# A change to a kernel

A Trainium2 kernel in raw Bass. Each change is traced through the code before it is run; then its result is given, and at the end why.

## The inputs

From the reference program:

~~~python
D_MODEL = 1024
BATCH = 1
SEQ = 512
DEPTH = 1
N_MIXERS = 4
QBLOCK = 128
NORM_EPS = 1e-6
NEG_BIG = -1e30
F32 = jnp.float32
DA_HEADS = 8
DA_HEAD_DIM = 64
DA_IN_WIDTH = 3 * DA_HEADS * 2 * DA_HEAD_DIM
NSA_HEADS = 16
NSA_KV_GROUPS = 2
NSA_HEAD_DIM = 64
NSA_QBLOCK = 64
CMP_BLOCK = 32
CMP_STRIDE = 16
CMP_HIDDEN = 256
SEL_BLOCK = 64
N_SELECT = 8
WINDOW = 512
NSA_IN_WIDTH = NSA_HEADS * NSA_HEAD_DIM + 6 * NSA_KV_GROUPS * NSA_HEAD_DIM + 3 * NSA_HEADS
GDN_HEADS = 8
GDN_HEAD_DIM = 128
GDN_CHUNK = 64
GDN_IN_WIDTH = 4 * GDN_HEADS * GDN_HEAD_DIM + 2 * GDN_HEADS
CONV_WIDTH = 4
LRU_WIDTH = D_MODEL
LRU_BLOCKS = 4
LRU_C = 8.0
N_GROUPS = 4
EXPERTS_PER_GROUP = 4
N_EXPERTS = N_GROUPS * EXPERTS_PER_GROUP
TOP_K_IN_GROUP = 2
D_EXPERT = 512
CTX_LEN = 256
GRID_W = 64
F_WIDTH = D_MODEL // 2
F_GROUPS = 4
F_GROUP_DIM = F_WIDTH // F_GROUPS
HEAD_DIM = 64
NA_WIDTH = D_MODEL - F_WIDTH
NA_HEADS = NA_WIDTH // HEAD_DIM
MIX_WIDTH = F_WIDTH + NA_WIDTH
WIN_ROWS_MAX = 8
def setup_inputs(seed=0):
    out = dict(first_inputs(seed))
    for name, value in second_inputs(seed + 1).items():
        if name != "x":
            out[name + "_2"] = value
    return out
def setup_inputs(seed=0):
    import zlib
    import numpy as np
    out = dict(_drawn_inputs(seed))
    spreads = {}
    factors = {'norm_ffn': 2.993,
     'da_q_norm': 4.668,
     'da_k_norm': 3.983,
     'da_lambda_q1': 2.874,
     'da_lambda_k2': 7.724,
     'da_subln': 3.412,
     'moe_b_group': 4.564,
     'moe_b_router': 8.0,
     'ctx_2': 2.855,
     'norm_g_2': 7.559,
     'b_ada_2': 3.702,
     'q_norm_g_2': 8.0,
     'k_norm_g_2': 8.0,
     'rel_bias_2': 40.174}
    for name, (base, spread) in spreads.items():
        noise = np.random.default_rng([zlib.crc32(name.encode()), seed]).standard_normal(out[name].shape)
        drawn = base * np.exp(spread * noise) if base else spread * noise
        out[name] = jnp.asarray(drawn.astype(out[name].dtype))
    for name, factor in factors.items():
        out[name] = (out[name] * factor).astype(out[name].dtype)
    return out
~~~

## The kernel

This version passes the check below. Parts that the changes do not touch are left out, as marked.

~~~python
from contextlib import ExitStack
import numpy as np
import concourse.bass as bass
from concourse import mybir
ALU = mybir.AluOpType
ACT = mybir.ActivationFunctionType
AX = mybir.AxisListType
F32 = mybir.dt.float32
I32 = mybir.dt.int32
U32 = mybir.dt.uint32
P = 128
SEQ, D = 512, 1024
TT = SEQ // P
KD = D // P
LAST = SEQ - P
EPS = 1e-6
HEADS, DH = 8, 64
CH = 512
QK_CHUNKS = 4
LAMBDA_INIT = 0.2
BIG = 1e30
GROUPS, PER_GROUP = 4, 4
# ... lines 23 to 33 stand in the diff
CT = CTX // P
GRID = 64
ROWS_G = SEQ // GRID
H2 = 8
W2 = 512
QC, KC = 16, 32
KEY_COL = [0, 8, 24, 32]
# ... lines 41 to 46 left out
W_IN, W_OUT, W_MOE = 0, (6, 9), 10
# ... lines 48 to 60 left out
def attention_steps(i):
    first, second = 2 * i, 2 * i + 1
    turned, rest = divmod(first - 12, HEADS)
    turned = turned if 0 <= turned < TT - 1 and rest == 0 else None
    todo = []
# ... lines 66 to 96 left out
def tail_steps(s):
    todo = []
    for name, at in (("o_raw0", 5), ("o_raw1", 9), ("o_mean", 10), ("o_norm", 11), ("x_add0", 19), ("x_add1", 23)):
        t, rest = divmod(s - at, HEADS)
        if 0 <= t < TT and rest == 0 and (name != "o_norm" or t == TT - 1):
            todo.append((name, t))
    if s == HEADS * TT + 3:
        todo.append(("ctx", 0))
    if HEADS * TT + 7 <= s < HEADS * TT + 11:
        todo.append(("cxT", s - HEADS * TT - 7))
    if s == HEADS * TT + 6:
        todo.append(("norm2_first", 0))
    if s == HEADS * TT + 8:
        todo.append(("norm2", 0))
    if HEADS * TT + 11 <= s < HEADS * TT + 15:
        todo.append(("xT2", s - HEADS * TT - 11))
    return todo
# ... lines 114 to 146 stand in the diff
SEVEN = ("q1", "k0", "k1"), ("v", "q", "u", "ng", "fg")
HALF = SEQ // 2
PRODUCTS = [("A11", "B11"), ("A12", "B21"), ("S2", "T2"), ("S1", "T1"), ("S3", "T3"), ("S4", "B22"), ("A22", "T4")]
# ... lines 150 to 169 left out
def mixer_steps(i):
    first, second = 2 * i, 2 * i + 1
    c = i // 2 - 1 if i >= 2 and i % 2 == 0 else None
    todo = []
# ... lines 174 to 194 left out
def build(nc, ctx, A, out):
    def sb(name, shape, dt=F32):
        return ctx.enter_context(nc.sbuf_tensor(name, shape, dt))
    def sem(name):
        return ctx.enter_context(nc.semaphore(name))
# ... lines 200 to 202 left out
    buf_c = sb("buf_c", [P, 4096])
    buf_d = sb("buf_d", [P, 4096])
    ring = sb("ring", [P, SLOTS, 4096])
    s_buf = sb("s_buf", [P, 2, 2, 512])
# ... lines 207 to 211 left out
    ones = sb("ones", [P, P])
# ... lines 213 to 237 left out
    r_a = sb("r_a", [P, TT, EXPERTS])
    r_b = sb("r_b", [P, TT, 4])
    r_c = sb("r_c", [P, TT, 4])
# ... lines 241 to 247 stand in the diff
    full_tiles = sb("full_tiles", [P, 4, EXPERTS])
    weight = sb("weight", [P, 2, TT])
    row_f = sb("row_f", [P, 2, TT])
    iota16 = sb("iota16", [P, 16])
    prio = sb("prio", [P, 4])
    row_i = sb("row_i", [P, 2, TT], I32)
    tok_i = sb("tok_i", [P, TT], I32)
    spill_i = sb("spill_i", [P, SPILL + 1], I32)
    place_f = sb("place_f", [P, 2, TT])
# ... lines 257 to 269 left out
    zeros = s_buf[:, 1, 1, P:2 * P]
# ... lines 271 to 273 left out
    slots_iota = s_buf[:, 1, 0, 0:P]
    sub_from = s_buf[:, 1, 0, P:P + SUB_SETS]
# ... lines 276 to 282 stand in the diff
    xs = buf_a[:, :].rearrange("p (t d) -> p t d", t=TT)
    v = xs
# ... lines 285 to 296 left out
    hid = buf_c[:, 3072:4096].rearrange("p (b f) -> p b f", b=2)
# ... lines 298 to 340 left out
    full = {c: [sem(f"{c}_full{i}") for i in range(2)] for c in ("sc", "tp", "mm")}
    free = {c: [sem(f"{c}_free{i}") for i in range(2)] for c in ("sc", "tp", "mm")}
    bufs = {"sc": SC, "tp": TP, "mm": MM}
    turn = {}
    count = {"sc": 0, "tp": 0, "mm": 0}
    def book(c, *key):
        turn[(c, *key)] = count[c]
        count[c] += 1
# ... lines 349 to 355 left out
        if place in ADA_ROWS_BEHIND:
# ... lines 357 to 396 left out
    for name, m in moe_steps():
        if name in ("gate", "up"):
            book("mm", name, m)
        elif name == "hid":
# ... lines 401 to 406 stand in the diff
        book("sc", "last", t)
    for i, item in enumerate(PROJ2):
# ... lines 409 to 413 left out
                book("tp", "x3T", 2 * x3_tile_in(*item) + b)
        book("mm", *item)
        if i >= 1 and PROJ2[i - 1] in QK2:
            book("tp", "qkT2", QK2.index(PROJ2[i - 1]))
# ... lines 418 to 446 left out
    def buf(c, n):
        return bufs[c][n % 2]
# ... lines 449 to 461 left out
    def claim(eng, c, n, more=0):
        if n >= 2:
            eng.wait_ge(free[c][n % 2], more + n // 2)
    def filled(eng, c, n, more=0):
        eng.wait_ge(full[c][n % 2], more + (n // 2 + 1))
    def drained(eng, c, n, more=0):
        eng.wait_ge(free[c][n % 2], more + (n // 2 + 1))
    def fill(ins, c, n):
        ins.then_inc(full[c][n % 2], 1)
    def drain(ins, c, n):
        ins.then_inc(free[c][n % 2], 1)
# ... lines 473 to 493 left out
    xs2_ready = sem("xs2_ready")
    w_rt_ready = sem("w_rt_ready")
# ... lines 496 to 501 stand in the diff
    x_first = [sem(f"x_first{j}") for j in range(4)]
    iota_ready = sem("iota_ready")
    pick_ready = sem("pick_ready")
    xg_ready = [sem(f"xg_ready{b}") for b in range(2)]
    y_stored = [sem(f"y_stored{b}") for b in range(2)]
# ... lines 507 to 513 left out
    spill_ready = sem("spill_ready")
# ... lines 515 to 548 left out
    def spill_count(eng):
        eng.wait_ge(spill_ready, 1)
# ... lines 551 to 553 left out
    def _(sp):
        def load(i, src, k=KD):
            dst = ring[:, i % SLOTS, :].rearrange("p (k n) -> p k n", k=k)
            sp.dma_start(dst, src).then_inc(w_landed[i % SLOTS], 16)
# ... lines 558 to 585 left out
        with nc.allow_non_contiguous_dma(reason="small vectors laid along partitions"):
# ... lines 587 to 593 left out
            sp.dma_start(b_rt[:, GROUPS:20], A["moe_b_router"].broadcast_to([P, EXPERTS])).then_inc(late_loaded, 16)
# ... lines 595 to 599 left out
        load(W_IN + 5, w_in[:, :, 5 * CH:6 * CH])
# ... lines 601 to 607 left out
        for c in range(2):
            load(W_OUT[c], w_out[:, :, c * CH:(c + 1) * CH])
        def matrix(m, e):
            name = ("moe_w_gate", "moe_w_up", "moe_w_down")[m]
# ... lines 612 to 618 stand in the diff
                filled(sp, "mm", turn["mm", ("gate", "up")[m], n])
        filled(sp, "tp", turn["tp", "ada_rows", ADA_CHUNKS - 1])
# ... lines 621 to 627 stand in the diff
                filled(sp, "sc", turn["sc", "scores", TT * HEADS - 1])
                for t in range(CT):
                    sp.dma_start(cx[:, t, :], A["ctx_2"][0, t * P:(t + 1) * P, :]).then_inc(ctx_loaded[t], 16)
# ... lines 631 to 641 left out
                filled(sp, "sc", turn["sc", "cv"])
            elif i in (2, 5):
# ... lines 644 to 650 stand in the diff
                with sp.If(spills > o):
                    e = sp.value_load(spill_i[0:1, bass.ds(o, 1)], min_val=0, max_val=EXPERTS - 1)
                    for m, (k, dst) in enumerate(((KD, ring[:, 1, :]), (KD, ring[:, 2, :]), (FC, ring[:, 1, :]))):
# ... lines 654 to 657 left out
                        sp.dma_start(dst.rearrange("p (k n) -> p k n", k=k), matrix(m, e)).then_inc(spill_w, 16)
        def load2(name, src, k=KD, n=512):
            i, _ = slot_of[name]
            sp.dma_start(ring[:, i, 0:k * n].rearrange("p (k n) -> p k n", k=k), src).then_inc(w_landed[i], 16)
# ... lines 662 to 671 stand in the diff
                else:
                    sp.wait_ge(product_done[1], 7 * (c - 3))
            load2(name, w_in2[:, :, PARTS[name] * W2:(PARTS[name] + 1) * W2])
            if name == "f_in":
                filled(sp, "sc", turn["sc", "down", SETS - 1])
# ... lines 677 to 711 left out
    def _(pe):
        mm, transpose = nc.tensor.matmul, nc.tensor.transpose
# ... lines 714 to 754 left out
        def seven_products(f, j):
            what = SEVEN[f][j]
            w = w_half(what)
            for step, (left, right) in enumerate(PRODUCTS, 1):
                before, b_step = divmod(7 * j + step - 1 - 6, 7)
                if before >= 0 and b_step == 0:
                    pe.wait_ge(p1_copied[f], before + 1)
                elif before >= 0:
                    pe.wait_ge(sum_done[f], 7 * before + SUMS_BEHIND[b_step])
# ... lines 764 to 793 left out
        for i in (0, 1, 2, 3, 16, 17):
# ... lines 795 to 818 left out
            if i == 2:
                pe.wait_ge(diag_ready, 1)
                mm(bank(0, 0, 6), ones[:], part["c11"], start=True, stop=True).then_inc(rstd_row_ready, 1)
            work_behind("unit", i)
        for s in range(ATTENTION_STEPS):
            for name, m in attention_steps(s):
# ... lines 825 to 836 left out
                elif name == "scores":
# ... lines 838 to 844 left out
                    for c in range(2):
                        rows = slice(c * DH, (c + 1) * DH)
# ... lines 847 to 934 left out
        for c in range(2):
            n = turn["mm", "g_x", c]
            claim(pe, "mm", n)
            fill(mm(buf("mm", n), ones[:], o_sb[:, c * 512:(c + 1) * 512], start=True, stop=True), "mm", n)
        cv_products(0, 4)
        n = turn["mm", "places"]
        claim(pe, "mm", n)
        pe.wait_ge(sel_ready, 1)
        pe.wait_ge(pool_consts, 3)
        for i in range(TT + 1):
            last = mm(buf("mm", n)[:, 0:(TT + 1) * 16], tri[:] if i == 0 else ones[:],
                      sel_pad[:, TT - i:2 * TT + 1 - i, :], start=(i == 0), stop=(i == TT))
        fill(last, "mm", n)
        cv_products(4, 8)
        n = turn["mm", "ids"]
# ... lines 950 to 956 stand in the diff
        def gate_or_up(m, s):
            n = turn["mm", ("gate", "up")[m], s]
            claim(pe, "mm", n)
            pe.wait_ge(x_ready, s + 1)
            tiles = [moe_tile(s, j) for j in range(4)]
            x_part = xsT[:, s % 4, :].rearrange("p (j k n) -> p j k n", j=4, k=KD)
            for q, r in (tiles[0], tiles[3]):
                landed(moe_load(q, m, r))
            for k in range(KD):
                for j, (q, r) in enumerate(tiles):
                    rows = slice(SUB * j, SUB * (j + 1))
                    last = mm(buf("mm", n)[rows, :], x_part[:, j, k, :], slot(moe_load(q, m, r))[:, k, :],
                              start=(k == 0), stop=(k == KD - 1))
            fill(last, "mm", n)
        def hid_transposes(s):
            drained(pe, "mm", turn["mm", "up", s])
# ... lines 973 to 975 left out
        def down(s):
            n = turn["sc", "down", s]
            claim(pe, "sc", n)
            drained(pe, "tp", turn["tp", "hid", s])
            tiles = [moe_tile(s, j) for j in range(4)]
            for q, r in (tiles[0], tiles[3]):
                landed(moe_load(q, 2, r))
            for m in range(2):
                for f in range(FC):
                    for j, (q, r) in enumerate(tiles):
                        rows = slice(SUB * j, SUB * (j + 1))
                        last = mm(buf("sc", n)[rows, m, :], hidT[:, s % 3, f * P + SUB * j:f * P + SUB * (j + 1)],
                                  slot(moe_load(q, 2, r), FC)[:, f, m * CH:(m + 1) * CH],
                                  start=(f == 0), stop=(f == FC - 1))
            fill(last, "sc", n)
        for name, s in moe_steps():
            if name == "gate":
                gate_or_up(0, s)
            elif name == "up":
                gate_or_up(1, s)
            elif name == "hid":
# ... lines 997 to 1002 stand in the diff
                for i in range(2 * TT):
                    c, t = i % 2, i // 2
                    pe.wait_ge(last_ready, i + 1)
                    last = mm(buf("mm", n)[:, t * P:(t + 1) * P], slot_pick[:, c * TT + t, :], ident[:],
                              start=(c == 0), stop=(c == 1))
                fill(last, "mm", n)
        spills = spill_count(pe)
        with pe.If(spills > 0):
            for s in (SETS - 2, SETS - 1):
                drained(pe, "tp", turn["tp", "hid", s])
                drained(pe, "sc", turn["sc", "down", s])
# ... lines 1014 to 1050 left out
        def last_rows(t):
            n = turn["sc", "last", t]
            claim(pe, "sc", n)
            if t == 0:
                drained(pe, "mm", turn["mm", "last_T"])
                drained(pe, "sc", turn["sc", "down", SETS - 1])
# ... lines 1057 to 1125 left out
        for s in range(MIXER_STEPS):
            for name, m in mixer_steps(s):
                c, g = divmod(m, 4)
                if name == "scores":
# ... lines 1130 to 1133 left out
                    for hh in range(2):
                        rows = slice(hh * DH, (hh + 1) * DH)
# ... lines 1136 to 1219 left out
    def _(act):
        S = nc.scalar
# ... lines 1222 to 1373 left out
        def y_copy(s):
# ... lines 1375 to 1379 left out
            if s >= 2:
                act.wait_ge(y_stored[s % 2], 16 * (s // 2))
            drain(S.copy(y_sb[:, s % 2, :].rearrange("p (m n) -> p m n", m=2), buf("sc", n)), "sc", n)
            drained(act, "sc", n)
            act.dma_start(y_d[s * P:(s + 1) * P, :], y_sb[:, s % 2, :]).then_inc(y_stored[s % 2], 16)
        for name, s in moe_steps():
            if name == "gate":
                n = turn["mm", "gate", s]
                filled(act, "mm", n)
                if s >= PASSES:
                    drained(act, "mm", turn["mm", "up", s - PASSES])
                ins = S.activation(sg[:, s % 3, :], buf("mm", n), ACT.Silu)
                drain(ins, "mm", n)
            elif name == "hid":
                n = turn["tp", "hid", s]
                filled(act, "tp", n)
                drain(S.copy(hidT[:, s % 3, :], buf("tp", n)), "tp", n)
            elif name == "down":
                y_copy(s)
            elif name == "last_T":
                n = turn["mm", "last_T"]
                filled(act, "mm", n)
# ... lines 1402 to 1408 stand in the diff
                with act.If(spills > o):
                    act.wait_ge(spill_pe, 4 * o + 3)
# ... lines 1411 to 1417 left out
                    act.dma_start(y_d[bass.ds(o * P + SETS * P, P), :], y_sb[:, 0, :]).then_inc(spill_y, 16)
# ... lines 1419 to 1474 left out
        def silu(n, dst, src):
            th, ch = Q_BLOCKS[n]
            rows = dst[:, 2 * ch:2 * ch + 2, th * HALF:(th + 1) * HALF]
            S.activation(rows, src.rearrange("p (f n) -> p f n", f=2), ACT.Silu).then_inc(gate_done, 1)
# ... lines 1479 to 1541 left out
    def _(dve):
        V = nc.vector
        links = [0]
        def link(ins):
            links[0] += 1
            ins.then_inc(dve_done, 1)
            dve.wait_ge(dve_done, links[0])
# ... lines 1549 to 1563 left out
        def ada_out(c):
# ... lines 1565 to 1574 left out
            if c < 4:
                dst = (mod_sh if c < 2 else mod_g)[:, :, cols]
                ins = V.tensor_tensor(dst, turned[:, :, 0:2].rearrange("p k b -> p b k"),
                                      added.unsqueeze(1).to_broadcast([P, 2, 4]), ALU.add)
            else:
                ins = V.tensor_tensor(gate_col[:, cols], turned[:, :, 0], added, ALU.add)
# ... lines 1581 to 1585 left out
        def first_lambda():
            dve.wait_ge(late_loaded, 10 * 16)
            link(V.tensor_tensor(lam_pr[:], lam_in[:, 0:2, :], lam_in[:, 2:4, :], ALU.mult))
            V.tensor_reduce(lam[:, 0:2], lam_pr[:], AX.X, ALU.add).then_inc(lam_sum, 1)
# ... lines 1590 to 1656 left out
        def scale_rows(t):
            filled(dve, "mm", turn["mm", "proj", t])
            dve.wait_ge(rstd_row_ready, 1)
            rows = hT[:, :, t * P:(t + 1) * P]
# ... lines 1661 to 1690 left out
        for j in range(3):
            at = 4 * j + 4
# ... lines 1693 to 1726 left out
        V.scalar_tensor_tensor(out=mod_g[:], in0=mod_g[:], scalar=1.0, in1=norm_g[:].unsqueeze(1).to_broadcast([P, 2, KD]),
                               op0=ALU.add, op1=ALU.mult).then_inc(mod_ready, 1)
# ... lines 1729 to 1736 left out
        V.tensor_tensor(w_rt[:], w_rt[:], gain2[:].unsqueeze(2).to_broadcast([P, KD, 20]), ALU.mult).then_inc(w_rt_ready, 1)
# ... lines 1738 to 1752 left out
        for s in range(ATTENTION_STEPS):
            for name, m in attention_steps(s):
# ... lines 1755 to 1763 left out
                        last = V.tensor_tensor_reduce(out=s_buf[:, b, c, 0:w], in0=buf("sc", n)[:, c, 0:w],
                                                      in1=dist[:, 512 - w:512], scale=-2.0 ** -(h + 1), scalar=3.0e38,
                                                      op0=ALU.add, op1=ALU.min, accum_out=nmx[:, b, c:c + 1])
                    drain(last, "sc", n)
                elif name == "pd":
# ... lines 1769 to 1775 left out
                    V.scalar_tensor_tensor(out=pd[:, b, 0:w], in0=s_buf[:, b, 1, 0:w], scalar=ratio[:, b, 1:2],
                                           in1=s_buf[:, b, 0, 0:w], op0=ALU.mult, op1=ALU.add).then_inc(pd_ready, 1)
# ... lines 1778 to 1801 left out
                    drain(V.tensor_tensor(xt, xt, buf("mm", n), ALU.add), "mm", n)
# ... lines 1803 to 1811 left out
                elif name == "norm2":
# ... lines 1813 to 1815 left out
                    V.tensor_tensor(gate_diag, ident[:].unsqueeze(1).to_broadcast([P, KD, P]),
                                    gate_col[:].unsqueeze(2).to_broadcast([P, KD, P]), ALU.mult).then_inc(gate_ready, 1)
# ... lines 1818 to 1820 left out
                    drain(V.tensor_copy(xT2[:, 2 * m + 1, 0:LAST], buf("tp", n)[:, 0:LAST]), "tp", n)
# ... lines 1822 to 1824 left out
        drain(V.tensor_copy(xT2[:, 4:8, LAST:SEQ], buf("tp", n).rearrange("p (k n) -> p k n", k=4)), "tp", n)
# ... lines 1826 to 1829 left out
        drain(V.tensor_tensor(logit[:], buf("mm", n)[:, 0:TT * 20].rearrange("p (t e) -> p t e", t=TT),
                              b_rt[:].unsqueeze(1).to_broadcast([P, TT, 20]), ALU.add), "mm", n)
# ... lines 1832 to 1840 left out
        V.tensor_tensor(g_exp[:], groups, wide(r_m[:, 0, :], GROUPS), ALU.subtract).then_inc(ge_in, 1)
# ... lines 1842 to 1847 left out
        V.tensor_tensor(in_group[:], in_group[:], wide(r_m[:, 1, :], PER_GROUP), ALU.subtract).then_inc(ge_in, 1)
# ... lines 1849 to 1851 left out
        link(V.scalar_tensor_tensor(out=in_group[:], in0=e_pick[:, 0], scalar=-4.0, in1=in_group[:],
                                    op0=ALU.mult, op1=ALU.add))
        link(V.tensor_reduce(r_m[:, 2, :], in_group[:], AX.X, ALU.max))
        first_of_max(e_pick[:, 1], in_group[:], r_m[:, 2, :])
        for c in range(2):
            last = V.tensor_tensor(picks[:, c].rearrange("p t (g e) -> p t g e", g=GROUPS),
                                   g_pick[:].unsqueeze(3).to_broadcast([P, TT, GROUPS, PER_GROUP]),
                                   e_pick[:, c].unsqueeze(2).to_broadcast([P, TT, GROUPS, PER_GROUP]), ALU.mult)
        link(last)
        V.tensor_tensor(sel[:], picks[:, 0], picks[:, 1], ALU.add).then_inc(sel_ready, 1)
        link(V.tensor_reduce(r_m[:, 3, :], g_exp[:], AX.X, ALU.add))
# ... lines 1863 to 1868 left out
        filled(dve, "mm", n)
        drain(V.tensor_copy(place, buf("mm", n)[:, 0:(TT + 1) * 16].rearrange("p (t e) -> p t e", e=16)), "mm", n)
# ... lines 1871 to 1877 stand in the diff
        dve.wait_ge(iota_ready, 1)
# ... lines 1879 to 1886 stand in the diff
            V.tensor_scalar(slot_pick[:, i, :].rearrange("p (q n) -> p q n", q=4),
                            slots_iota[:, 0:SUB].unsqueeze(1).to_broadcast([P, 4, SUB]), slot_f[:, i:i + 1],
# ... lines 1889 to 1923 stand in the diff
                c, t = i % 2, i // 2
                j = c * TT + t
                V.tensor_scalar(slot_pick[:, j, :], slots_iota, slot_f[:, j:j + 1], weight[:, c, t:t + 1],
                                ALU.is_equal, ALU.mult).then_inc(last_ready, 1)
        def x_turn(s):
            if s == 0:
                for j in range(4):
# ... lines 1931 to 1934 left out
                    last = V.tensor_tensor(part, part, gain2[:].unsqueeze(2).to_broadcast([P, KD, SUB]), ALU.mult)
# ... lines 1936 to 1939 left out
            if s >= 4:
                filled(dve, "mm", turn["mm", "up", s - 4])
# ... lines 1942 to 1944 left out
            V.tensor_tensor(part, part, gain2[:].unsqueeze(1).unsqueeze(3).to_broadcast([P, 4, KD, SUB]),
                            ALU.mult).then_inc(x_ready, 1)
        def by_row(ap):
            return ap.rearrange("p (q k) -> p q k", k=FC)
        for name, s in moe_steps():
            if name == "x":
# ... lines 1951 to 1956 stand in the diff
                n = turn["mm", "up", s]
                drained(dve, "mm", turn["mm", "gate", s])
                filled(dve, "mm", n)
                if s >= 2:
                    filled(dve, "tp", turn["tp", "hid", s - 2])
                drain(V.tensor_tensor(hid[:, s % 2, :].rearrange("p (k q) -> p q k", k=FC), by_row(sg[:, s % 3, :]),
                                      by_row(buf("mm", n)), ALU.mult), "mm", n)
        spills = spill_count(dve)
        with dve.If(spills > 0):
            with dve.Fori(0, SPILL) as o:
# ... lines 1967 to 1988 left out
            drain(V.tensor_tensor(xt, xt, buf("sc", n), ALU.add), "sc", n)
# ... lines 1990 to 2002 left out
                last = V.tensor_scalar(x3T[:, k, t * P:(t + 1) * P], buf("tp", n)[:, (k - 4) * P:(k - 3) * P],
                                       mod_g[:, 0, k:k + 1], mod_sh[:, 0, k:k + 1], ALU.mult, ALU.add)
# ... lines 2005 to 2105 left out
        V.tensor_tensor(u[:, 2:4, 0:256], two(part["c11"]), two(part["c21"]), ALU.subtract).then_inc(u_ready, 1)
# ... lines 2107 to 2117 left out
        def mirrored(m, n):
# ... lines 2119 to 2128 left out
            drain(V.tensor_tensor(y[:, :, 257:512:2], odd[:, :, ::-1], sin_odd[:, :, ::-1], ALU.subtract), "sc", n)
# ... lines 2130 to 2132 left out
            drain(V.tensor_tensor(xt, xt, buf("sc", n), ALU.add), "sc", n)
            drained(dve, "sc", n)
        def add_out(n, t, a):
# ... lines 2136 to 2140 left out
            ins = V.tensor_tensor(xt, xt, buf("sc", n)[:, a, :], ALU.add)
# ... lines 2142 to 2146 left out
        for s in range(MIXER_STEPS):
            for name, m in mixer_steps(s):
# ... lines 2149 to 2153 left out
                    link(V.tensor_reduce(den[:, m % 2, :], buf("sc", n)[:, :, 256:512], AX.X, ALU.min))
# ... lines 2155 to 2165 left out
                    drain(V.tensor_tensor(mixT[:, 2 * (m - 4):2 * (m - 4) + 2, :], buf("sc", n),
                                          fgT[:, 2 * (m - 4):2 * (m - 4) + 2, :], ALU.mult), "sc", n)
# ... lines 2168 to 2177 left out
                elif name == "gate":
# ... lines 2179 to 2184 left out
                    drain(V.tensor_tensor(scaled, back(buf("tp", n)), grid(ngT[:, :, :]), ALU.mult), "tp", n)
                    drained(dve, "tp", n)
                    filled(dve, "mm", n_o)
                    ins = V.tensor_tensor(grid(mixT[:, 4:8, :]), back(buf("mm", n_o)), scaled, ALU.mult)
# ... lines 2189 to 2194 left out
    def _(pool):
        G = nc.gpsimd
        links = [0]
        def link(ins):
            links[0] += 1
            ins.then_inc(pool_done, 1)
            pool.wait_ge(pool_done, links[0])
        link(G.memset(half[:], -0.5))
        link(G.memset(ones[:], 1.0))
        G.affine_select(out=ident[:], in_=ones[:], compare_op=ALU.is_equal, fill=0.0, base=0,
                        pattern=[[1, P]], channel_multiplier=-1).then_inc(pool_consts, 1)
# ... lines 2206 to 2208 left out
        def power(dst, src, width, signal):
            G.tensor_tensor(dst, src, half[:, 0:width], ALU.pow).then_inc(signal, 1)
# ... lines 2211 to 2214 left out
        G.memset(o_sb[:, 0:KD * 32], 0.0)
        link(G.iota(dist, pattern=[[1, 512]], base=P - 512, channel_multiplier=-1,
                    allow_small_or_imprecise_dtypes=True))
        G.affine_select(out=dist, in_=dist, compare_op=ALU.is_ge, fill=-BIG, base=512 - P,
                        pattern=[[-1, 512]], channel_multiplier=1).then_inc(pool_consts, 1)
        G.affine_select(out=tri[:], in_=ones[:], compare_op=ALU.is_gt, fill=0.0, base=0,
# ... lines 2221 to 2227 stand in the diff
        G.iota(tok_i[:], pattern=[[P, TT]], base=0, channel_multiplier=1).then_inc(pool_consts, 1)
        pool.wait_ge(pool_consts, 3)
        pool.dma_start(ids_d.rearrange("(p c) a -> p (c a)", p=P), zeros[:, 0:ROWS // P].bitcast(I32)).then_inc(ids_zeroed, 16)
# ... lines 2231 to 2240 left out
        pool.dma_start(y_d[(SETS - 1) * P:ROWS, :].rearrange("(p s) n -> p s n", p=P),
                       ring[:, 2, 0:D].unsqueeze(1).to_broadcast([P, SPILL + 1, D])).then_inc(y_zeroed, 16)
# ... lines 2243 to 2253 left out
        for t_last, tiles in ((TT - 2, range(TT - 1)), (TT - 1, [TT - 1])):
            norm2_power(t_last)
            if t_last == TT - 2:
                G.iota(sub_from, pattern=[[SUB, SUB_SETS]], base=0, channel_multiplier=0,
                       allow_small_or_imprecise_dtypes=True)
                G.iota(slots_iota, pattern=[[-1, P]], base=0, channel_multiplier=0,
                       allow_small_or_imprecise_dtypes=True).then_inc(iota_ready, 1)
            for t in tiles:
# ... lines 2262 to 2265 left out
        for s in range(SETS):
            if s >= 2:
# ... lines 2268 to 2273 stand in the diff
                                        ).then_inc(xg_ready[s % 2] if s > 0 else x_first[j], 16)
        pool.wait_ge(rows_ready, 1)
        pool.wait_ge(ids_zeroed, 16)
        spills = spill_count(pool)
        with pool.If(spills > 0):
            for c in range(2):
                for t in range(TT):
                    pool.indirect_dma_start(out=ids_d, out_offset=bass.IndirectOffsetOnAxis(ap=row_i[:, c, t:t + 1], axis=0),
                                            in_=tok_i[:, t:t + 1], in_offset=None).then_inc(ids_stored, 16)
            pool.wait_ge(ids_stored, 8 * 16)
        for o in range(SPILL):
            with pool.If(spills > o):
                pool.wait_ge(spill_pe, 4 * o + 1)
                pool.dma_start(idx[:, SUB_SETS:SUB_SETS + 1], ids_d[(SETS + o) * P:(SETS + o + 1) * P, :]).then_inc(spill_idx, 16)
                pool.wait_ge(spill_idx, 16 * (o + 1))
                pool.indirect_dma_start(out=xg[:, 0, :], out_offset=None, in_=xn_d,
                                        in_offset=bass.IndirectOffsetOnAxis(ap=idx[:, SUB_SETS:SUB_SETS + 1], axis=0)
# ... lines 2291 to 2298 stand in the diff
            for c in range(2):
                i = 2 * t + c
                pool.indirect_dma_start(out=yg[i % 4], out_offset=None, in_=y_d,
                                        in_offset=bass.IndirectOffsetOnAxis(ap=row_i[:, c, t:t + 1], axis=0)
# ... lines 2303 to 2318 left out
        def bias_table(i):
            shift = (16, 8, 0)[i]
            G.tensor_tensor(bias[i].rearrange("p (h r n) -> p r h n", h=H2, r=ROWS_G),
                            mask[:, i, :].unsqueeze(1).unsqueeze(1).to_broadcast([P, ROWS_G, H2, KC]),
                            rel[:, :, :, shift:shift + KC], ALU.subtract).then_inc(bias_ready, 1)
        for j in range(CT, len(QK2)):
            qk_power(j)
            if j == len(QK2) - 1:
# ... lines 2327 to 2337 left out
                G.tensor_copy(dft[:, :, 1, ODD:256], dft_in[:, 1, :, 1:FREQ:2]).then_inc(dft_ready, 1)
# ... lines 2339 to 2343 left out
        for a in range(2):
# ... lines 2345 to 2347 left out
            for k in range(KD):
                w = ring[:, i, k * CH:(k + 1) * CH]
                G.tensor_tensor(w, w, g_x[:, a * CH:(a + 1) * CH], ALU.mult).then_inc(w_out_gated, 1)
# ... lines 2351 to 2354 left out
def _shape_constants():
# ... lines 2356 to 2363 left out
    for tile in (0, 1, 3):
        q = tile * QC + QC - 1 - np.arange(P) % QC
        first = np.clip(q - QC // 2, 0, GRID - QC)[:, None]
        key = KEY_COL[tile] + np.arange(KC)[None, :]
# ... lines 2368 to 2390 left out
~~~

## The check

Each version is built for the chip and then run in the instruction-level simulator with its race detector on. The run must end, and the outputs must be finite and agree with the reference within bounds. A version can fail by a data race, a semaphore race, a deadlock, NaN or inf, wrong values, a read of memory that it has not written, or a refusal by the build. The simulator fills memory that was never written with NaN and refuses most reads of bytes that still belong to an earlier tile. The race detector takes semaphore waits and drains, with what follows from them, as order. Queue order serves between TensorE's matmuls and transposes, except in the row-tile case below; on another engine it does not order a compute instruction's write after an earlier compute instruction's read, whatever the distance. It also counts as data races, when nothing orders them, two engines on one PSUM bank and 32-partition quadrant, reads included; two matmuls from different row tiles of one tiling mode into one bank and quadrant; and two Pool instructions in which different Q7 cores both read or both write the same 16 partitions, the cores being counted from each operand's start partition. A wait on an engine's compute instruction covers its earlier compute instructions. Most reads of SBUF or PSUM bytes last written under another tensor's name are refused, padding included.

## Change 1, to the kernel above

~~~diff
--- before.py
+++ after.py
@@ -23,11 +23,13 @@
 EXPERTS = GROUPS * PER_GROUP
 F = 512
 FC = F // P
-CAP, SUB = 96, 32
+CAP, SMALL, SUB = 96, 64, 32
 PASSES = 3
-QUADS = EXPERTS // 4
-SETS = QUADS * PASSES
-SPILL = 10
+TRIOS = 4
+SETS = PASSES + 2 * TRIOS
+FIXED, FREE = 4, 12
+WIDE = 2 * TRIOS
+SPILL = 12
 ROWS = (SETS + SPILL) * P
 TO_SUB = 1.5 * SUB * 2.0 ** 23
 CTX = 256
@@ -114,33 +116,37 @@
 TAIL_OT = [HEADS * TT + 5, HEADS * TT + 6]
 ATTENTION_STEPS = HEADS * TT // 2 + 8
 def moe_steps():
-    todo = [("x", 0)]
-    for q in range(QUADS):
-        a, b, c = (PASSES * q + p for p in range(PASSES))
-        if q == 0:
-            todo += [("gate", a), ("up", a), ("gate", b), ("gate", c), ("picks", 0)]
-        else:
-            todo += [("gate", a), ("x", c), ("gate", b), ("gate", c), ("up", a)]
-        todo += [("up", b), ("hid", a), ("up", c)]
-        todo += [("hid", b), ("down", a)]
-        if q == 0:
-            todo.append(("last_T", 0))
-        todo += [("hid", c), ("down", b)]
-        if q < QUADS - 1:
-            todo.append(("x", c + 1))
-        todo.append(("down", c))
-        if q < QUADS - 1:
-            todo.append(("x", c + 2))
+    a, b, c = range(PASSES)
+    todo = [("x", a), ("rows", 0), ("gate", a), ("up", a), ("ids2", 0), ("gate", b), ("gate", c), ("picks", 0),
+            ("up", b), ("hid", a), ("up", c), ("hid", b), ("down", a), ("last_T", 0), ("hid", c), ("down", b),
+            ("x", c + 1), ("down", c), ("x", c + 2)]
+    for r in range(TRIOS):
+        a, b = PASSES + 2 * r, PASSES + 2 * r + 1
+        todo += [("gate", a), ("gate", b)]
+        if r < TRIOS - 1:
+            todo.append(("x", a + 2))
+        todo += [("up", a), ("up", b), ("hid", a), ("down", a)]
+        if r < TRIOS - 1:
+            todo.append(("x", b + 2))
+        todo += [("hid", b), ("down", b)]
     return todo
 def x_set_in(m, s):
     return s + 1 if m == 0 and s < PASSES - 1 else None
 SUB_SETS = 4 * SETS
+FIXED_SUBS = 4 * PASSES
+FREE_SUBS = SUB_SETS - FIXED_SUBS
 def moe_tile(s, j):
-    q, p = divmod(s, PASSES)
-    return q, (4 * p + j) // PASSES
+    if s < PASSES:
+        return 0, (4 * s + j) // PASSES
+    r, second = divmod(s - PASSES, 2)
+    return 1 + r, (1 + j // 2) if second else j // 3
+def last_set_of(q, r):
+    return min(r, PASSES - 1) if q == 0 else PASSES + 2 * (q - 1) + min(r, 1)
 FIRST_LOADS = [(0, 0), (1, 0), (0, 1), (0, 2), (0, 3), (1, 1)]
 def moe_load(q, m, r):
-    return W_MOE + (FIRST_LOADS.index((m, r)) if (q, m, r) < (1, 0, 0) and (m, r) in FIRST_LOADS else 12 * q + 4 * m + r)
+    if q == 0:
+        return W_MOE + (FIRST_LOADS.index((m, r)) if (m, r) in FIRST_LOADS else 4 * m + r)
+    return W_MOE + 12 + 9 * (q - 1) + 3 * m + r
 PROJ2 = ([("ck", t) for t in range(CT)]
          + [("k", t) for t in range(TT)])
 QK2 = PROJ2 + [("q", n) for n in range(4)]
@@ -241,7 +247,9 @@
     r_m = sb("r_m", [P, 6, TT])
     picks = sb("picks", [P, 2, TT, EXPERTS])
     sel_pad = sb("sel_pad", [P, 2 * TT + 1, EXPERTS])
-    row_96 = sb("row_96", [P, EXPERTS])
+    row_from = sb("row_from", [P, EXPERTS])
+    cap = sb("cap", [P, EXPERTS])
+    row_at = sb("row_at", [P, FREE])
     quarter = sb("quarter", [P, 1])
     set_f = sb("set_f", [P, 2 * TT])
     slot_f = sb("slot_f", [P, 2 * TT])
@@ -276,7 +284,12 @@
     idx = o_sb[:, 512:512 + SUB_SETS + 1].bitcast(I32)
     place = s_buf[:, 0, 0, 384:384 + (TT + 1) * EXPERTS].rearrange("p (t e) -> p t e", e=EXPERTS)
     r_d = s_buf[:, 0, 0, 256:384].rearrange("p (c t e) -> p c t e", c=2, t=TT)
-    sub_pick = s_buf[:, 1, 1, 0:2 * TT * SUB_SETS].rearrange("p (i s) -> p i s", i=2 * TT)
+    sub_pick = s_buf[:, 1, 1, 0:2 * TT * FIXED_SUBS].rearrange("p (i s) -> p i s", i=2 * TT)
+    sub_pick2 = s_buf[:, 1, 1, 2 * TT * FIXED_SUBS:2 * TT * SUB_SETS].rearrange("p (i s) -> p i s", i=2 * TT)
+    narrow_from = r_c[:, 0, 0:1]
+    expert_at = s_buf[:, 0, 1, 192:192 + FREE].bitcast(I32)
+    at_place = s_buf[:, 0, 0, 0:FREE * FREE].rearrange("p (e q) -> p e q", e=FREE)
+    at_place_by = s_buf[:, 0, 1, 32:32 + FREE * FREE].rearrange("p (e q) -> p e q", e=FREE)
     slot_pick = pd[:, :, :].rearrange("p a (b n) -> p (a b) n", n=P)
     lam_in = buf_d[:, 2048:2048 + 4 * DH].rearrange("p (n d) -> p n d", n=4)
     lam_pr = buf_d[:, 2304:2304 + 2 * DH].rearrange("p (n d) -> p n d", n=2)
@@ -401,6 +414,8 @@
             book("tp", "hid", m)
         elif name == "down":
             book("sc", "down", m)
+        elif name == "ids2":
+            book("tp", "ids2")
         elif name == "last_T":
             book("mm", "last_T")
     for t in range(TT):
@@ -496,6 +511,8 @@
     ge_in, ge_out = sem("ge_in"), sem("ge_out")
     sel_ready = sem("sel_ready")
     rows_ready = sem("rows_ready")
+    experts_known = sem("experts_known")
+    subs_ready = sem("subs_ready")
     y_zeroed = sem("y_zeroed")
     xn_stored, ids_zeroed, ids_stored = sem("xn_stored"), sem("ids_zeroed"), sem("ids_stored")
     x_turned, x_ready, xq_stored = sem("x_turned"), sem("x_ready"), sem("xq_stored")
@@ -612,7 +629,7 @@
             src = A[name][0, e] if isinstance(e, int) else A[name][0, bass.ds(e, 1)].rearrange("a r n -> (a r) n")
             return src.rearrange("(p k) n -> p k n", p=P)
         def used(q, m, r):
-            n = PASSES * q + min(r, PASSES - 1)
+            n = last_set_of(q, r)
             if m == 2:
                 filled(sp, "sc", turn["sc", "down", n])
             else:
@@ -621,7 +638,13 @@
         sp.dma_start(ring[:, 1, :].rearrange("p (k n) -> p k n", k=KD),
                      A["w_in_2"][0].rearrange("(k p) n -> p k n", p=P)[:, :, PARTS["v"] * W2:(PARTS["v"] + 1) * W2]
                      ).then_inc(cv_w_landed, 16)
-        order = sorted(((q, m, r) for q in range(QUADS) for m in range(3) for r in range(4)), key=lambda e: moe_load(*e))
+        order = sorted([(0, m, r) for m in range(3) for r in range(FIXED)]
+                       + [(1 + q, m, r) for q in range(TRIOS) for m in range(3) for r in range(3)], key=lambda e: moe_load(*e))
+        def expert(q, r):
+            if q == 0:
+                return r
+            place = 2 * (q - 1) + r if r < 2 else WIDE + q - 1
+            return sp.value_load(expert_at[0:1, place:place + 1], min_val=FIXED, max_val=EXPERTS - 1)
         for i in [0, 1, 4, 2, 5, 3, *range(SLOTS, len(order))]:
             q, m, r = order[i]
             if i == 2:
@@ -644,7 +667,9 @@
                 filled(sp, "mm", turn["mm", "w_out", 2 * TT - (2 if i == 2 else 1)])
             else:
                 used(*order[i - SLOTS])
-            load(moe_load(q, m, r), matrix(m, 4 * q + r), FC if m == 2 else KD)
+            if (q, m, r) == (1, 0, 0):
+                sp.wait_ge(experts_known, 1)
+            load(moe_load(q, m, r), matrix(m, expert(q, r)), FC if m == 2 else KD)
         spills = spill_count(sp)
         with sp.If(spills > 0):
             with sp.Fori(0, SPILL) as o:
@@ -662,10 +687,7 @@
         w_in2 = A["w_in_2"][0].rearrange("(k p) n -> p k n", p=P)
         for c, name in enumerate(("k", "v", "q", "f_in", "na_gate", "f_gate")):
             if c < 3:
-                if c < 2:
-                    filled(sp, "mm", turn["mm", "up", SETS - 1])
-                else:
-                    filled(sp, "sc", turn["sc", "down", SETS - 3])
+                filled(sp, "mm", turn["mm", "up", SETS - (2 if c == 0 else 1)])
             else:
                 if c == 3:
                     filled(sp, "mm", turn["mm", "k", TT - 1])
@@ -950,7 +972,7 @@
         claim(pe, "mm", n)
         for i in range(2 * TT):
             pe.wait_ge(pick_ready, i + 1)
-            last = mm(buf("mm", n)[:, 0:SUB_SETS], slot_pick[:, i, :], sub_pick[:, i, :],
+            last = mm(buf("mm", n)[:, 0:FIXED_SUBS], slot_pick[:, i, :], sub_pick[:, i, :],
                       start=(i == 0), stop=(i == 2 * TT - 1))
         fill(last, "mm", n)
         cv_products(8, CT * KD)
@@ -997,6 +1019,14 @@
                 hid_transposes(s)
             elif name == "down":
                 down(s)
+            elif name == "ids2":
+                n = turn["tp", "ids2"]
+                claim(pe, "tp", n)
+                pe.wait_ge(subs_ready, 1)
+                for i in range(2 * TT):
+                    last = mm(buf("tp", n)[:, 0:FREE_SUBS], slot_pick[:, i, :], sub_pick2[:, i, :],
+                              start=(i == 0), stop=(i == 2 * TT - 1))
+                fill(last, "tp", n)
             elif name == "last_T":
                 n = turn["mm", "last_T"]
                 claim(pe, "mm", n)
@@ -1402,7 +1432,7 @@
                 drain(S.copy(last_pick, buf("mm", n)), "mm", n)
         spills = spill_count(act)
         with act.If(spills > 0):
-            act.wait_ge(y_stored[0], 16 * SETS // 2)
+            act.wait_ge(y_stored[0], 16 * (SETS // 2))
             act.sem_inc(spill_y, 16)
             act.sem_inc(spill_act, 1)
             with act.Fori(0, SPILL) as o:
@@ -1871,7 +1901,7 @@
         drained(dve, "mm", n)
         link(V.tensor_scalar(r_a[:], place[:, 0:TT, :], float(CAP), float(2 * ROWS), ALU.is_ge, ALU.mult))
         link(V.tensor_tensor(r_a[:], r_a[:], place[:, 0:TT, :], ALU.add))
-        link(V.tensor_tensor(r_a[:], r_a[:], row_96[:].unsqueeze(1).to_broadcast([P, TT, EXPERTS]), ALU.add))
+        link(V.tensor_tensor(r_a[:], r_a[:], row_from[:].unsqueeze(1).to_broadcast([P, TT, EXPERTS]), ALU.add))
         link(V.tensor_tensor(r_d, picks[:], r_a[:].unsqueeze(1).to_broadcast([P, 2, TT, EXPERTS]), ALU.mult))
         link(V.tensor_reduce(place_f[:], r_d, AX.X, ALU.add))
         at_row = place_f[:].rearrange("p c t -> p (c t)")
@@ -1879,8 +1909,8 @@
         link(V.tensor_scalar(set_f[:], at_row, 0.5 - SUB / 2, TO_SUB, ALU.add, ALU.add))
         link(V.scalar_tensor_tensor(out=slot_f[:], in0=set_f[:], scalar=TO_SUB, in1=at_row,
                                     op0=ALU.subtract, op1=ALU.subtract))
-        V.scalar_tensor_tensor(out=sub_pick, in0=set_f[:].unsqueeze(2).to_broadcast([P, 2 * TT, SUB_SETS]), scalar=TO_SUB,
-                               in1=sub_from[:].unsqueeze(1).to_broadcast([P, 2 * TT, SUB_SETS]),
+        V.scalar_tensor_tensor(out=sub_pick, in0=set_f[:].unsqueeze(2).to_broadcast([P, 2 * TT, FIXED_SUBS]), scalar=TO_SUB,
+                               in1=sub_from[:, 0:FIXED_SUBS].unsqueeze(1).to_broadcast([P, 2 * TT, FIXED_SUBS]),
                                op0=ALU.subtract, op1=ALU.is_equal)
         for i in range(2 * TT):
             c, t = divmod(i, TT)
@@ -1889,35 +1919,76 @@
                             tok_f[:, t:t + 1], ALU.is_equal, ALU.mult).then_inc(pick_ready, 1)
         n = turn["mm", "ids"]
         filled(dve, "mm", n)
-        drain(V.tensor_scalar(idx[:, 0:SUB_SETS], buf("mm", n)[:, 0:SUB_SETS], 4.0, quarter[:], ALU.mult, ALU.add),
+        drain(V.tensor_scalar(idx[:, 0:FIXED_SUBS], buf("mm", n)[:, 0:FIXED_SUBS], 4.0, quarter[:], ALU.mult, ALU.add),
               "mm", n)
         length = place[:, TT, :]
-        tiles, upto = full_tiles[:, 0, :], full_tiles[:, 1, :]
-        link(V.tensor_scalar(tiles, length, float(CAP), None, ALU.is_gt))
-        for q in (1, 2, 3):
-            link(V.scalar_tensor_tensor(out=tiles, in0=length, scalar=float(CAP + q * P), in1=tiles,
-                                        op0=ALU.is_gt, op1=ALU.add))
-        link(V.tensor_tensor_scan(upto, ones[:, 0:16], tiles, 0.0, ALU.mult, ALU.add))
-        before = s_buf[:, 0, 0, 0:SPILL * EXPERTS].rearrange("p (o e) -> p o e", o=SPILL)
-        spill_f = s_buf[:, 0, 1, 0:SPILL + 1]
-        link(V.tensor_tensor(before, upto.unsqueeze(1).to_broadcast([P, SPILL, EXPERTS]),
-                             iota16[:, 0:SPILL].unsqueeze(2).to_broadcast([P, SPILL, EXPERTS]), ALU.is_le))
-        V.tensor_reduce(spill_f[:, 0:SPILL], before, AX.X, ALU.add)
-        link(V.tensor_copy(spill_f[:, SPILL:SPILL + 1], upto[:, EXPERTS - 1:EXPERTS]))
-        link(V.tensor_scalar(spill_f, spill_f, float(EXPERTS - 1), None, ALU.min))
-        V.tensor_copy(spill_i[:], spill_f).then_inc(spill_ready, 1)
-        spill_base, step_back = full_tiles[:, 2, :], full_tiles[:, 3, :]
-        link(V.tensor_tensor(spill_base, upto, tiles, ALU.subtract))
-        link(V.tensor_scalar(spill_base, spill_base, float(P), float(SETS * P - CAP), ALU.mult, ALU.add))
-        link(V.tensor_tensor(step_back, row_96[:], spill_base, ALU.subtract))
-        link(V.tensor_scalar(r_a[:], place[:, 0:TT, :], float(CAP), None, ALU.is_lt))
-        link(V.tensor_tensor(r_a[:], r_a[:], step_back.unsqueeze(1).to_broadcast([P, TT, EXPERTS]), ALU.mult))
-        link(V.tensor_tensor(r_a[:], r_a[:], spill_base.unsqueeze(1).to_broadcast([P, TT, EXPERTS]), ALU.add))
-        link(V.tensor_tensor(r_a[:], r_a[:], place[:, 0:TT, :], ALU.add))
-        for c in range(2):
-            link(V.tensor_tensor(picks[:, c], picks[:, c], r_a[:], ALU.mult))
-            link(V.tensor_reduce(row_f[:, c, :], picks[:, c], AX.X, ALU.add))
-        V.tensor_copy(row_i[:], row_f[:]).then_inc(rows_ready, 1)
+        few, few_upto, shift, at = (full_tiles[:, i, 0:FREE] for i in range(4))
+        link(V.tensor_scalar(few, length[:, FIXED:EXPERTS], float(SMALL), None, ALU.is_le))
+        link(V.tensor_tensor_scan(few_upto, ones[:, 0:FREE], few, 0.0, ALU.mult, ALU.add))
+        link(V.tensor_scalar(narrow_from, few_upto[:, FREE - 1:FREE], -1.0, float(FREE - 1), ALU.mult, ALU.add))
+        link(V.scalar_tensor_tensor(out=shift, in0=few_upto, scalar=2.0, in1=iota16[:, 0:FREE],
+                                    op0=ALU.mult, op1=ALU.subtract))
+        link(V.scalar_tensor_tensor(out=shift, in0=shift, scalar=narrow_from, in1=few, op0=ALU.add, op1=ALU.mult))
+        link(V.tensor_tensor(at, iota16[:, 0:FREE], few_upto, ALU.subtract))
+        link(V.tensor_tensor(at, at, shift, ALU.add))
+        link(V.tensor_tensor(at_place, at.unsqueeze(2).to_broadcast([P, FREE, FREE]),
+                             iota16[:, 0:FREE].unsqueeze(1).to_broadcast([P, FREE, FREE]), ALU.is_equal))
+        link(V.tensor_tensor(at_place_by, at_place, iota16[:, FIXED:EXPERTS].unsqueeze(2).to_broadcast([P, FREE, FREE]),
+                             ALU.mult))
+        link(V.tensor_reduce(shift, at_place_by.rearrange("p e q -> p q e"), AX.X, ALU.add))
+        V.tensor_copy(expert_at, shift).then_inc(experts_known, 1)
+        def rows_and_spills():
+            link(V.tensor_tensor(at_place_by, at_place, row_at[:].unsqueeze(1).to_broadcast([P, FREE, FREE]), ALU.mult))
+            link(V.tensor_reduce(row_from[:, FIXED:EXPERTS], at_place_by, AX.X, ALU.add))
+            link(V.tensor_scalar(cap[:, FIXED:EXPERTS], at, float(WIDE), float(CAP - SMALL), ALU.is_lt, ALU.mult))
+            link(V.tensor_scalar(cap[:, FIXED:EXPERTS], cap[:, FIXED:EXPERTS], float(SMALL), None, ALU.add))
+            wide_cap = cap[:].unsqueeze(1).to_broadcast([P, TT, EXPERTS])
+            link(V.tensor_tensor(r_a[:], place[:, 0:TT, :], wide_cap, ALU.is_ge))
+            link(V.scalar_tensor_tensor(out=r_a[:], in0=r_a[:], scalar=float(2 * ROWS), in1=place[:, 0:TT, :],
+                                        op0=ALU.mult, op1=ALU.add))
+            link(V.tensor_tensor(r_a[:], r_a[:], row_from[:].unsqueeze(1).to_broadcast([P, TT, EXPERTS]), ALU.add))
+            link(V.tensor_tensor(r_d, picks[:], r_a[:].unsqueeze(1).to_broadcast([P, 2, TT, EXPERTS]), ALU.mult))
+            link(V.tensor_reduce(place_f[:], r_d, AX.X, ALU.add))
+            link(V.tensor_scalar(set_f[:], at_row, 0.5 - SUB / 2, TO_SUB, ALU.add, ALU.add))
+            V.scalar_tensor_tensor(out=sub_pick2, in0=set_f[:].unsqueeze(2).to_broadcast([P, 2 * TT, FREE_SUBS]),
+                                   scalar=TO_SUB,
+                                   in1=sub_from[:, FIXED_SUBS:SUB_SETS].unsqueeze(1).to_broadcast([P, 2 * TT, FREE_SUBS]),
+                                   op0=ALU.subtract, op1=ALU.is_equal).then_inc(subs_ready, 1)
+            tiles, upto = full_tiles[:, 0, :], full_tiles[:, 1, :]
+            over = full_tiles[:, 2, :]
+            link(V.tensor_tensor(over, length, cap[:], ALU.subtract))
+            link(V.tensor_scalar(tiles, over, 0.0, None, ALU.is_gt))
+            for q in (1, 2, 3):
+                link(V.scalar_tensor_tensor(out=tiles, in0=over, scalar=float(q * P), in1=tiles,
+                                            op0=ALU.is_gt, op1=ALU.add))
+            link(V.tensor_tensor_scan(upto, ones[:, 0:16], tiles, 0.0, ALU.mult, ALU.add))
+            before = s_buf[:, 0, 0, 0:SPILL * EXPERTS].rearrange("p (o e) -> p o e", o=SPILL)
+            spill_f = s_buf[:, 0, 1, 0:SPILL + 1]
+            link(V.tensor_tensor(before, upto.unsqueeze(1).to_broadcast([P, SPILL, EXPERTS]),
+                                 iota16[:, 0:SPILL].unsqueeze(2).to_broadcast([P, SPILL, EXPERTS]), ALU.is_le))
+            V.tensor_reduce(spill_f[:, 0:SPILL], before, AX.X, ALU.add)
+            link(V.tensor_copy(spill_f[:, SPILL:SPILL + 1], upto[:, EXPERTS - 1:EXPERTS]))
+            link(V.tensor_scalar(spill_f, spill_f, float(EXPERTS - 1), None, ALU.min))
+            V.tensor_copy(spill_i[:], spill_f).then_inc(spill_ready, 1)
+            spill_base, step_back = full_tiles[:, 2, :], full_tiles[:, 3, :]
+            link(V.tensor_tensor(spill_base, upto, tiles, ALU.subtract))
+            link(V.scalar_tensor_tensor(out=spill_base, in0=spill_base, scalar=float(P), in1=cap[:],
+                                        op0=ALU.mult, op1=ALU.subtract))
+            link(V.tensor_scalar(spill_base, spill_base, float(SETS * P), None, ALU.add))
+            link(V.tensor_tensor(step_back, row_from[:], spill_base, ALU.subtract))
+            link(V.tensor_tensor(r_a[:], place[:, 0:TT, :], wide_cap, ALU.is_lt))
+            link(V.tensor_tensor(r_a[:], r_a[:], step_back.unsqueeze(1).to_broadcast([P, TT, EXPERTS]), ALU.mult))
+            link(V.tensor_tensor(r_a[:], r_a[:], spill_base.unsqueeze(1).to_broadcast([P, TT, EXPERTS]), ALU.add))
+            link(V.tensor_tensor(r_a[:], r_a[:], place[:, 0:TT, :], ALU.add))
+            for c in range(2):
+                link(V.tensor_tensor(picks[:, c], picks[:, c], r_a[:], ALU.mult))
+                link(V.tensor_reduce(row_f[:, c, :], picks[:, c], AX.X, ALU.add))
+            V.tensor_copy(row_i[:], row_f[:]).then_inc(rows_ready, 1)
+        def ids_of_free():
+            n = turn["tp", "ids2"]
+            filled(dve, "tp", n)
+            drain(V.tensor_scalar(idx[:, FIXED_SUBS:SUB_SETS], buf("tp", n)[:, 0:FREE_SUBS], 4.0, quarter[:],
+                                  ALU.mult, ALU.add), "tp", n)
         def last_picks():
             link(V.tensor_scalar(slot_f[:], at_row, -1.0, float((SETS - 1) * P), ALU.mult, ALU.add))
             for i in range(2 * TT):
@@ -1951,6 +2022,10 @@
                 x_turn(s)
             elif name == "gate" and x_set_in(0, s) is not None:
                 x_turn(x_set_in(0, s))
+            elif name == "rows":
+                rows_and_spills()
+            elif name == "ids2":
+                ids_of_free()
             elif name == "picks":
                 last_picks()
             elif name == "up":
@@ -2221,7 +2296,14 @@
                         pattern=[[1, P]], channel_multiplier=-1)
         G.iota(iota16[:], pattern=[[1, 16]], base=0, channel_multiplier=0, allow_small_or_imprecise_dtypes=True)
         G.iota(prio[:], pattern=[[-1, 4]], base=4, channel_multiplier=0, allow_small_or_imprecise_dtypes=True)
-        G.iota(row_96[:], pattern=[[CAP, EXPERTS]], base=0, channel_multiplier=0, allow_small_or_imprecise_dtypes=True)
+        G.iota(row_from[:, 0:FIXED], pattern=[[CAP, FIXED]], base=0, channel_multiplier=0,
+               allow_small_or_imprecise_dtypes=True)
+        G.memset(row_from[:, FIXED:EXPERTS], float(2 * ROWS))
+        G.memset(cap[:], float(CAP))
+        G.iota(row_at[:, 0:WIDE], pattern=[[2 * P, TRIOS], [CAP, 2]], base=PASSES * P, channel_multiplier=0,
+               allow_small_or_imprecise_dtypes=True)
+        G.iota(row_at[:, WIDE:FREE], pattern=[[2 * P, TRIOS]], base=PASSES * P + 2 * CAP, channel_multiplier=0,
+               allow_small_or_imprecise_dtypes=True)
         link(G.memset(zeros[:], 0.0))
         G.memset(sel_pad[:], 0.0)
         G.iota(tok_f[:], pattern=[[P, TT]], base=0, channel_multiplier=1, allow_small_or_imprecise_dtypes=True)
@@ -2268,6 +2350,8 @@
                 pool.wait_ge(x_turned, s - 1)
             if s == 0:
                 pool.wait_ge(xq_stored, 4 * TT * 16)
+            elif s == PASSES:
+                drained(pool, "tp", turn["tp", "ids2"])
             for j in range(4):
                 pool.indirect_dma_start(out=xg[:, s % 2, j * 256:(j + 1) * 256], out_offset=None, in_=xn_quarters,
                                         in_offset=bass.IndirectOffsetOnAxis(ap=idx[:, 4 * s + j:4 * s + j + 1], axis=0)
@@ -2291,8 +2375,8 @@
                                         ).then_inc(spill_x, 16)
                 pool.wait_ge(spill_y, 16 * (o + 2))
         pool.wait_ge(y_zeroed, 16)
-        pool.wait_ge(y_stored[0], 16 * SETS // 2)
-        pool.wait_ge(y_stored[1], 16 * (SETS // 2 - 1))
+        for parity in range(2):
+            pool.wait_ge(y_stored[parity], 16 * (SETS // 2))
         def gather_rows(t):
             if t >= 2:
                 pool.wait_ge(yg_used, t - 1)
~~~

### Trace

1. Hunks in order.
- Constants: SETS 12→11, SPILL 10→12, ROWS = 23·128 = 2944.
- `moe_steps`, `moe_tile`, `last_set_of`, `moe_load`: one group of 3 sets, then 4 trios of 2 sets.
- Tensors: `row_96` becomes `row_from`; `cap` and `row_at` are new.
- Views: `sub_pick` shrinks; `sub_pick2`, `narrow_from`, `expert_at`, `at_place`, `at_place_by` are new.
- Booking: a "tp" turn for ids2. Semaphores: `experts_known`, `subs_ready`.
- SP: `used`, `order`, dynamic experts, waits for the k, v, q loads.
- PE: ids narrowed to 12 columns, ids2 added. ACT: `y_stored` count.
- DVE: routing rewritten, `rows_and_spills`, `ids_of_free`.
- Pool: constants, a wait at s == 3, final `y_stored` waits.

2. Set layout. A trio has 256 rows: 96 + 96 + 64. `moe_tile` gives r = 0,0,0,1 for the first set and 1,1,2,2 for the second. That is rows 0-95 for r0, 96-191 for r1, 192-255 for r2. `tiles[0]` and `tiles[3]` name both experts of either set, so the two `landed` calls cover every weight read. `last_set_of` gives a, b, b, which agrees.

3. Load numbers. q = 0 takes offsets 0..11: the six first loads, then (1,2), (1,3) as 6, 7 and m = 2 as 8..11. Trios take 12 + 9(q-1) + 3m + r, up to 47. There are 48 loads as before, without gaps. SLOTS is not printed; the first-load list and the indices suggest 6. The last trio is then 49..57: up in slots 4, 5, 0 and down in 1, 2, 3. The old last up loads were 50..53 in slots 2..5, with down r0 in slot 0. The old waits (up, up, down SETS-3) fit slots 4, 5, 0. The new waits fit too: slot 4 is r0, last used at SETS-2; slots 5 and 0 are r1 and r2, last used at SETS-1. `slot_of` is left out, but the numbers are consistent.

4. Does the ring deadlock? Trio down loads (offsets 6..8) wait for the gates of r0..r2, which need only offsets 0..2. The next trio's gates replace the up weights, used before its gates are issued. Load (1,0,0) also waits on `experts_known`, which DVE raises before its MoE loop. No cycle.

5. Expert permutation. `few_upto` is an inclusive count. For a non-few expert, at = e - few_upto, its index among the large ones. For the k-th few: shift = 2k - e + 11 - total, so at = k + 11 - total, from 12 - total to 11. This is a permutation of 0..11. The reduction over e of `at_place` × iota16[4:16] yields 4..15, inside the `value_load` bounds. `row_at` holds 384 + 256r + {0, 96} at places 2r, 2r+1 and 576 + 256r at 8 + r, matching `expert(q, r)`. The two-level iota writes a flat eight-column slice; its element counts agree.

6. Slots. The first pass gives free experts `row_from` 2·ROWS = 5888, divisible by 32. All real starts are also multiples of 32. Therefore `slot_f` and `slot_pick` do not change between passes, and ids2 can reuse `slot_pick`. TO_SUB has a spacing of 32, so the rounding is unchanged.

7. Overlays in `s_buf`, block (0,0): `at_place` 0:144, `before` 0:192, `r_d` 256:384, `place` 384:464. Disjoint where both live. Block (0,1): `spill_f` 0:13, `at_place_by` 32:176, `expert_at` 192:204. `sub_pick` 0:96 and `sub_pick2` 96:352 stay within the old 384. `sub_from` has 44 columns. Where `last_pick` lives is left out, so a clash with `expert_at` cannot be tested.

8. DVE hazards. `V.tensor_copy(expert_at, shift)` carries no link, while `over` later rewrites `full_tiles[:, 2]`. Many linked instructions lie between; waiting on a later DVE completion covers the earlier one. `at` in row 3 is last read by the `cap` line, before `step_back`. `few` in row 0 is dead when `tiles` replaces it. `set_f` is rewritten after the `filled(... "ids")` wait and several links, so the unlinked `sub_pick` read is over. `spill_f` has a link before it is used.

9. `narrow_from` takes r_c[:, 0, 0:1]. The lines using `r_c` are partly left out; the weights are computed before the "places" copy, so routing temporaries should be dead by then.

10. Pool constants. `row_from`, `cap` and `row_at` are written before the `tok_i` iota that raises `pool_consts` to 3, and before the later `iota_ready` that DVE waits on. The first `row_from` read precedes that second wait, at the place where `row_96` was read. The DVE wait for it is in unprinted lines; the new writes occupy the same queue position as row_96's. DVE's write of `cap` follows `iota_ready`, so it is ordered after the memset.

11. ids2. PE claims tp, waits `subs_ready`, runs eight matmuls of 32 columns. DVE order: x0, rows, x1 (at gate 0), up 0, ids2, x2. PE order: gate 0, up 0, ids2, gate 1, gate 2. Pool reaches s = 3 after gathers 0..2 and waits for the ids2 drain; none of those steps needs s = 3. No deadlock. `last_picks` overwrites `slot_pick` only after `filled(dve, "tp", n)`, so PE has finished reading it. The tp booking stands before hid 0, matching PE issue order, and each claim orders the increments of a parity.

12. x sets. Sequence x0, x1, x2, x3, x4, then 5..10 from three trios: eleven. In trio r = 0, x5 waits for up 1 and x6 for up 2, both earlier. `hid` s%2, `sg` s%3 and `hidT` s%3 keep their waits: hid 3 on ACT comes after `y_copy(0)`.

13. `y_stored`. Is 16·(11//2) = 80 short for parity 0, which has sets 0,2,4,6,8,10? The old code waited 96 for parity 0 and 80 for parity 1, although parity 1 had six sets; so the last set, 11, is not stored but goes through `last_rows`. Now set 10 is the unstored one, leaving five per parity: 80 each is exact. `y_zeroed` covers (SPILL+1)·P rows from SETS-1. Would the last set, now even, sit in y_sb[:, 0] that the spill uses? Its copy precedes the `y_stored` wait in unprinted lines, which suggests its own buffer, since without that wait `y_sb` would race.

14. Spill count. The `tiles` thresholds 0, 128, 256, 384 reach 448 = 512 - 64. `spill_base` = 128·before - cap + 1408, so the first spilled place lands at 1408. `before` has 12·16 = 192 columns, below 256.

15. Build questions. 36 SP `value_load` calls hold registers; the Trainium skill does not say how many a builder allows. SBUF growth is about 120 bytes per partition. The "sc" parity after MoE shifts by one, and the printed users go by `turn`.

16. Weighing: no printed line fails. The riskiest new access is ids2's reuse of `slot_pick` against `last_picks`, closed by `filled(dve, "tp", n)`. What remains open is the unprinted home of `last_pick` and the register count. The forecast is a pass.

Verdict before the run: it passes the check (chance of passing: 75 in 100).

### Result

The version failed with a data race.

~~~text
RaceCondition: Single-core race (core 0)
WRITE(buf_c) without proper synchronization with prior op READ(buf_c) which is DVE instruction #575, but this WRITE is only synchronized with DVE instructions through #574. The current op is SDMA packets on SWDGE queue 0 (qPoolDynamic) engines 0,1,2,3,4,5,6,7,8,9,10,11,12,13,14,15 (#50 on engine 0).
Prior Instruction I-6564 : DVE TensorTensor wait:S[tp_full1]>=47 out=[dt.float32@buf_c_set+3072:[[4096, 128], [1, 128], [128, 4]]] in=[dt.float32@buf_c_set+512:[[4096, 128], [1, 512]], dt.float32@psum_set+3072:[[4096, 128], [1, 512]]] op=AluOpType.mult  update:S[mm_free0]++1
Current Instruction I-7519 :  PL DMACopy out=[dt.float32@buf_c_set:[[4096, 128], [1, 1024]]] in=[dt.float32@y_d_set:[[1024, 2944], [1, 1024]], dt.int32@row_i_set:[[8, 128], [1, 1]], R[Pool_last_index_7517]] queue=qPoolDynamic mode=Copy oob_is_err=True cce_op=AluOpType.bypass single_packet=False ant_dge_precooked=False  update:S[yg_ready0]+=16
~~~

## Trying a fix

The Pool gather into `buf_c` columns 0-1023 (`yg_ready0`) may overwrite an operand that DVE #575 still reads. That multiply reads column 512, `sg` slot 1, and writes `hid` slot 0 at 3072; together with tp_full1>=47 this is set 10 of `up`. `gather_rows` waits only for stores. Formerly set 10 was stored, which covered its reads, and set 11 used slot 2. With `SETS = PASSES + 2 * TRIOS` the unstored set is 10, in slot 1. Store 9 follows `down(9)`, which needs `up` 9, probably #574, but not the drain of `up` 10. Pool must therefore wait for set 10's consumers. The fill of its `down` follows its transposes and `hidT` copy too, so it covers `hid` and `hidT`, should other `yg` tiles lie there; an `up` drain would not.

~~~diff
--- before.py
+++ after.py
@@ -2378,4 +2378,5 @@
         for parity in range(2):
             pool.wait_ge(y_stored[parity], 16 * (SETS // 2))
+        filled(pool, "sc", turn["sc", "down", SETS - 1])
         def gather_rows(t):
             if t >= 2:
~~~

The fill of `down` 10 comes after PE waited for the drain of `up` 10, so DVE #575 is finished before any gather writes `buf_c`. `down` 10 needs no later Pool work, so no cycle arises. A later increment of that semaphore comes from PE behind a `claim`, and SP already waits on the same count. What remains is a second fault in unprinted lines, such as the home of the last set's copy, or later parity changes. Chance of passing: 77 in 100.

The patched version passed the check.

The run confirms that waiting for set 10's `down` fill ends the race; nothing was run on a chip. The patch adds more order than the reported pair needs: a drain of `up` 10 suffices there, so the gathers can no longer overlap `down` 10. The wider reach guesses at the left-out `yg`. "waits only for stores" is false: `rows_ready` is awaited too. tp_full1's 47 cannot be recounted from printed lines; set 4 shares set 10's remainders, but its awaited store follows the drain of its `up`, so the read is set 10's.

## Why change 1 failed

The race detector's rule decides: a DMA's write must be ordered after an engine's earlier read by waits or drains and what follows from them. Before the change, `down(10)` came after the transposes of hid 11, which wait for the drain of `up` 11, so the last awaited store proved all the DVE multiplies done. A chip has no such order between this DMA and DVE either; yet the matmuls of `up` 10 precede `down(9)`, so the overlap may never occur there. That is unclear.

The trace in hindsight. Step 13 stopped too early. Its count of `y_stored` ("80 each is exact") is right, but it treated the count as all that the wait had to give. It never asked which reads of `buf_c` the wait proves finished. In the new `todo += [("up", a), ("up", b), ("hid", a), ("down", a)]`, the chain behind the last awaited store ends at the first `up` of the pair.

Step 12 checked `sg` and `hid` only for reuse inside the MoE loop, not for the next owner of the bytes. `hid = buf_c[:, 3072:4096]` is printed, as are the gather and its waits, although the places of `sg` and of the buffers in `yg` are not; the message gives those of the pair that raced. Step 16's "no printed line fails" is false for the same reason, and its list of what remains open misses this access.

Step 13's inference about the last copy's buffer and step 9's "should be dead by then" rest on unprinted lines. The runs show nothing against either: the patched version leaves both places as they were. Step 5's permutation and step 14's spill base hold.

To carry over. When a change reorders a pipeline's steps or alters which item is last, follow each wait at the loop's end back through the chain and list which final reads it proves done. A correct semaphore count does not show that the buffer's next writer is ordered after its last reader.
